# A change to a kernel

A Trainium2 kernel in Tile. Each change is traced through the code before it is run; then its result is given, and at the end why.

## The inputs

From the reference program:

~~~python
D_MODEL = 1024
BATCH = 1
SEQ = 128
DEPTH = 2
DEC_BATCH = 1
DEC_SEQ = 256
PAST_LEN = 128
GRID_W = 64
N_MIXERS = 2
N_DELTA = (DEPTH + 1) // 2
N_ATTN = DEPTH // 2
DN_DK = 128
DN_DV = 128
DN_HEADS = D_MODEL // DN_DK
DN_CONV = 3
DN_CHUNK = 64
DN_KD = DN_HEADS * DN_DK
DN_VD = DN_HEADS * DN_DV
DN_QKV = 2 * DN_KD + DN_VD
DN_PROJ = DN_QKV + DN_VD + 4 * DN_HEADS
AT_HEAD_DIM = 64
AT_HEADS = D_MODEL // AT_HEAD_DIM
AT_KV_HEADS = AT_HEADS // 4
AT_GROUPS = AT_HEADS // AT_KV_HEADS
AT_WINDOW = 128
AT_QBLK = 128
AT_PROJ = (AT_HEADS + 2 * AT_KV_HEADS) * AT_HEAD_DIM
ROPE_BASE = 10000.0
FFN_DIM = ((8 * D_MODEL // 3 + 127) // 128) * 128
FFN_CONV = 3
EPS = 1e-6
kernel_name = "hybrid_deltanet_swa_diffusion_step"
F32 = jnp.float32
_drawn_inputs = setup_inputs
def setup_inputs(seed: int = 0) -> dict:
    key = jax.random.key(seed)
    ks = jax.random.split(key, 24)
    nrm = lambda k, s, sc: jax.random.normal(k, s, F32) * sc
    D = D_MODEL
    return {
        "x_prompt": nrm(ks[0], (BATCH, SEQ, D), 1.0),
        "x_sample": nrm(ks[1], (DEC_BATCH, DEC_SEQ, D), 1.0),
        "state_delta": nrm(ks[2], (DEC_BATCH, N_DELTA, 2, DN_HEADS, DN_DK, DN_DV), 0.2),
        "cache_k": nrm(ks[3], (DEC_BATCH, N_ATTN, PAST_LEN, AT_KV_HEADS, AT_HEAD_DIM), 1.0),
        "cache_v": nrm(ks[4], (DEC_BATCH, N_ATTN, PAST_LEN, AT_KV_HEADS, AT_HEAD_DIM), 1.0),
        "c": nrm(ks[5], (DEC_BATCH, D), 1.0),
        "c_ctx": nrm(ks[6], (D,), 1.0),
        "w_ada": nrm(ks[7], (DEPTH, D, 6 * D), 0.5 * D ** -0.5),
        "b_ada": nrm(ks[8], (DEPTH, 6 * D), 0.02),
        "norm_g": 1.0 + nrm(ks[9], (DEPTH, 4, D), 0.1),
        "dn_w_in": nrm(ks[10], (N_DELTA, D, DN_PROJ), D ** -0.5),
        "dn_conv_w": nrm(ks[11], (N_DELTA, DN_CONV, DN_QKV), DN_CONV ** -0.5),
        "dn_a_log": jnp.log(jax.random.uniform(ks[12], (N_DELTA, 2, DN_HEADS), F32, 1.0, 16.0)),
        "dn_dt_bias": jax.random.uniform(ks[13], (N_DELTA, 2, DN_HEADS), F32, -4.6, -2.3),
        "dn_onorm_g": 1.0 + nrm(ks[14], (N_DELTA, DN_DV), 0.1),
        "dn_w_out": nrm(ks[15], (N_DELTA, DN_VD, D), DN_VD ** -0.5),
        "at_w_qkv": nrm(ks[16], (N_ATTN, D, AT_PROJ), D ** -0.5),
        "at_sink": nrm(ks[17], (N_ATTN, AT_HEADS), 0.5),
        "at_w_o": nrm(ks[18], (N_ATTN, AT_HEADS * AT_HEAD_DIM, D), (AT_HEADS * AT_HEAD_DIM) ** -0.5),
        "ffn_w_up": nrm(ks[19], (DEPTH, D, 2 * FFN_DIM), D ** -0.5),
        "ffn_conv_w": nrm(ks[20], (DEPTH, FFN_CONV, 2 * FFN_DIM), FFN_CONV ** -0.5),
        "ffn_conv_b": nrm(ks[21], (DEPTH, 2 * FFN_DIM), 0.02),
        "ffn_w_down": nrm(ks[22], (DEPTH, FFN_DIM, D), FFN_DIM ** -0.5),
    }
def setup_inputs(seed=0):
    import zlib
    import numpy as np
    out = dict(_drawn_inputs(seed))
    spreads = {}
    factors = {'at_sink': 8.0, 'ffn_conv_b': 5.424}
    for name, (base, spread) in spreads.items():
        noise = np.random.default_rng([zlib.crc32(name.encode()), seed]).standard_normal(out[name].shape)
        drawn = base * np.exp(spread * noise) if base else spread * noise
        out[name] = __import__('jax').numpy.asarray(drawn.astype(out[name].dtype))
    for name, factor in factors.items():
        out[name] = (out[name] * factor).astype(out[name].dtype)
    return out
~~~

## The kernel

This version passes the check below. Parts that the changes do not touch are left out, as marked.

~~~python
import math
from collections import deque
from contextlib import ExitStack
import numpy as np
import concourse.bass as bass
import concourse.bacc as bacc
import concourse.tile as tile
from concourse import mybir
from concourse.bass_utils import run_bass_kernel_spmd
F32 = mybir.dt.float32
F32R = mybir.dt.float32r
BF16 = mybir.dt.bfloat16
# ... lines 13 to 16 left out
NTOK = 384
# ... lines 18 to 31 left out
NB = 3
# ... lines 33 to 45 left out
ZD = 1
# ... lines 47 to 58 left out
class Event:
    def __init__(self):
        self.time, self.waiters = None, []
class Slots:
    def __init__(self, items=()):
        self.items = deque((i, 0.0) for i in items)
        self.waiters = []
class Task:
# ... lines 67 to 70 left out
    def prio(self):
        return self.urgency() if callable(self.urgency) else self.urgency
class Sched:
# ... lines 74 to 76 left out
        self.eng, self.start, self.cost, self.acts, self.bw, self.seq = None, 0.0, 0.0, [], 0.0, 0
        self.work = {}
    def spawn(self, gen, prio):
        t = Task(gen, prio)
        self.acts.append(lambda end: self._begin(t, end))
        return t.done
    def set(self, ev):
        self.acts.append(lambda end: self._set(ev, end))
    def put(self, slots, *items):
        for i in items:
            self.acts.append(lambda end, i=i: self._put(slots, i, end))
# ... lines 88 to 95 left out
    def dma(self, nbytes):
        self.use("Q", DQ)
        beg = max(self.start + self.cost + DL1, self.bw)
        self.bw = beg + max(DMIN, nbytes / (DBW * 1e3))
        ev = Event()
        ev.time = self.bw + DL2
        return ev
# ... lines 103 to 106 left out
        ev.time = time
# ... lines 108 to 110 left out
        ev.waiters = []
    def _put(self, slots, item, time):
        slots.items.append((item, time))
        slots.waiters.sort(key=lambda w: w[0].prio)
# ... lines 115 to 121 left out
    def _advance(self, t, val):
        granted = self.eng is not None
        while True:
# ... lines 125 to 151 left out
            if isinstance(req, Event):
                if req.time is None:
                    req.waiters.append(t)
                    return
                t.ready = max(t.ready, req.time + HOP)
            else:
                slots, n = req
                if len(slots.items) < n or any(w[0].prio <= t.prio for w in slots.waiters):
                    slots.waiters.append((t, n))
# ... lines 161 to 163 left out
    def run(self):
# ... lines 165 to 167 left out
        while True:
# ... lines 169 to 174 left out
            for t in self.pending:
                prio = t.prio
# ... lines 177 to 186 left out
class Engine:
    def __init__(self, sched, letter, eng):
        self.sched, self.letter, self.eng, self.table = sched, letter, eng, None
    def __getattr__(self, name):
        f = getattr(self.eng, name)
        def call(out, *a, lag=False, **k):
            n = math.prod(out.shape[1:])
            if self.letter == "A":
                columns = sum(w in k and not isinstance(k[w], float) for w in ("scale", "bias"))
                cost = n / 1200 + (0.155 if name == "copy" else 0.19) + 0.07 * columns + 0.19 * ("accum_out" in k)
                if name == "activation" and a[1] in TABLES and a[1] != self.table:
                    self.table, cost = a[1], cost + 1.28
            elif self.letter == "V":
                cost = n / 960 + {"scalar_tensor_tensor": 0.21, "tensor_tensor_reduce": 0.29}.get(name, 0.15)
            elif k.get("op") == ALU.pow:
                cost = 0.5 + 0.16 * n
            else:
                cost = 0.15 + n / (1000 if name == "memset" else 400)
            self.sched.use(self.letter, cost + (SAME[self.letter] if lag else 0.0))
            return f(out, *a, **k)
        return call
class Net:
    def __init__(self, ctx, tc, ins, outs):
# ... lines 210 to 212 left out
        self.s, self.mode = Sched(), (4, 4)
        self.A, self.V, self.G = (Engine(self.s, l, e) for l, e in (("A", nc.scalar), ("V", nc.vector), ("G", nc.gpsimd)))
        self.cp = ctx.enter_context(tc.tile_pool(name="const", bufs=1))
        ps = ctx.enter_context(tc.tile_pool(name="ps", bufs=1, space=bass.MemoryType.PSUM))
        self.dp = ctx.enter_context(tc.tile_pool(name="dram", bufs=1, space=bass.MemoryType.DRAM))
        banks = [ps.tile([128, 512], F32, name=f"bank{n}") for n in range(8)]
        self.pj, self.bk = Slots(banks[:3]), Slots(banks[3:])
# ... lines 220 to 222 left out
        self.x = c("x", [128, 3, D])
        self.hhi = c("hhi", [128, KD, NTOK], F32R)
        self.hlo = c("hlo", [128, KD, NTOK], F32R)
        self.raws = Slots([c(f"raw{n}", [128, 1024]) for n in range(RB)])
        self.ws = Slots([tuple(c(f"w{p}{n}", [128, 1024], F32R) for p in ("hi", "lo")) for n in range(WB)])
        self.loaded, self.wready = Slots(), Slots()
        self.junk = c("junk", [128, 512], BF16)
# ... lines 230 to 236 stand in the diff
            cost = max(0.114, n / 2400 + 0.0133) if k == 128 else n / 2400 + 0.093
        elif "tile_position" in kw:
            cost = n / 2400
        elif k == 128 and m == 128:
# ... lines 241 to 247 stand in the diff
        self.mode = mode
        self.s.use("P", cost)
    def tr(self, out, src, ident):
        self.nc.tensor.transpose(out, src, ident)
        self.pe(0.11, (4, 4))
    def dma(self, out, src):
        ev = self.s.dma(4 * math.prod(out.shape))
        self.nc.sync.dma_start(out=out, in_=src)
        return ev
    def load(self, out, src):
        yield "Q"
        ev = self.dma(out, src)
        yield ev
    def power(self, out, src, half):
        self.G.tensor_tensor(out, src, half[:, :math.prod(out.shape[1:])], op=ALU.pow)
    def t_load(self):
        while self.wsrc:
            yield from self.load_tiles(1)
    def load_tiles(self, n):
        for _ in range(n):
            raw = yield self.raws, 1
            yield "Q"
            self.s.put(self.loaded, (raw, self.dma(raw, self.wsrc.pop(0))))
    def t_split(self):
        for _ in range(self.nw):
# ... lines 273 to 277 left out
            yield from self.split(raw, *w)
# ... lines 279 to 281 left out
        if not any(item is o for o in self.once):
# ... lines 283 to 290 left out
        bank = yield (self.pj if m < 3 else self.bk), 1
# ... lines 292 to 310 left out
        self.V.tensor_tensor(lo, src, hi.bitcast(F32), op=ALU.subtract)
# ... lines 312 to 321 left out
        bank = yield self.pj, 1
# ... lines 323 to 371 left out
        csil, self.ident = c("csil", [128, 2, KD]), c("ident", [128, 128])
# ... lines 373 to 375 left out
        ev = self.dma(csil, i["c_both"])
# ... lines 377 to 379 left out
        for n, tiles in enumerate((2, 0, 2, 0, 2, 0, 0, 0)):
# ... lines 381 to 392 left out
        ev = self.dma(self.tri, i["k_tri"])
# ... lines 394 to 413 left out
        for l, n, half in self.msrc:
# ... lines 415 to 468 left out
    def mod_first(self, g):
# ... lines 470 to 472 left out
        bank = yield self.bk, 1
        for half in range(nk):
# ... lines 475 to 489 left out
        bank = yield self.bk, 1
# ... lines 491 to 495 left out
        src = bank[:, 0:4 * nk].rearrange("p (q f s) -> p q s f", q=2, s=2)
# ... lines 497 to 500 left out
        self.V.scalar_tensor_tensor(dst, dst, 1.0, gcol, op0=ALU.add, op1=ALU.mult)
# ... lines 502 to 532 left out
        ev = self.dma(self.adram[l][w].rearrange("s (f d) -> (s f) d", f=8), ab[16:32])
# ... lines 534 to 542 left out
        ev = self.dma(self.gdram[l][w].rearrange("s (f d) -> (s f) d", f=8), r)
# ... lines 544 to 551 left out
        hi, lo, one = tiles
# ... lines 553 to 589 left out
    def t_block(self, b, c):
        t, prio = self.stat[b], 1 + 0.1 * b
# ... lines 592 to 627 left out
    def t_quarter(self, b, g, c):
        s = 0 if b == 0 else 1
        yield c["shift"][1]
        bank = yield self.bk, 1
        pv = bank.rearrange("p (k t) -> p k t", k=4)
        yield "P"
        n = 8 * s + 4 * g
        one = c["shift"][0][2][:, n:n + 4].unsqueeze(2).to_broadcast([128, 4, 128])
# ... lines 636 to 649 left out
        self.V.tensor_tensor(lo, pv, hi.bitcast(F32), op=ALU.subtract)
        self.s.put(self.bk, bank)
        self.s.set(c["rg"][b][g])
    def t_first(self, b):
# ... lines 654 to 663 left out
        for g in range(2):
# ... lines 665 to 669 left out
            pv = bank.rearrange("p (k t) -> p k t", k=4)
# ... lines 671 to 713 left out
    def tm(self, act, ready, plan, l, w, tail, nxt, hook=None):
# ... lines 715 to 718 left out
        full = {k: Event() for k in uses}
# ... lines 720 to 796 left out
    def ffn(self, l, nxt):
        tc = self.tc
        with tc.tile_pool(name=f"ffn{l}", bufs=1) as pool:
# ... lines 800 to 840 left out
    def t_gates(self, bank, pool):
        i, V, A = self.i, self.V, self.A
        al, ev = self.al
# ... lines 844 to 847 left out
        bank = yield self.bk, 1
        pt = bank[:, :96].rearrange("p (b c) -> p b c", b=3)
# ... lines 850 to 863 left out
        V.tensor_scalar(x0, x, 0.0, None, op0=ALU.max)
# ... lines 865 to 868 left out
        V.tensor_scalar(z, y, 2.0, None, op0=ALU.add)
        V.reciprocal(z, z)
        V.tensor_tensor(z, z, y, op=ALU.mult)
        V.tensor_tensor(z2, z, z, op=ALU.mult)
# ... lines 873 to 875 left out
        V.scalar_tensor_tensor(q, q, 1.0, z, op0=ALU.add, op1=ALU.mult)
        V.scalar_tensor_tensor(q, q, 2.0, x0, op0=ALU.mult, op1=ALU.add)
# ... lines 878 to 884 left out
        for b in range(3):
            for d in range(2):
                self.mm(gcp[:, b, 8 * d:8 * d + 8], self.tri[:, d, :], gv[:, b, d, :], start=True, stop=True)
        self.mm(pg[:, 48:96], self.ones, g.rearrange("p b c -> p (b c)"), start=True, stop=True)
        self.gd = self.dp.tile([8, 2, NTOK], F32, name="gcdram")
# ... lines 890 to 896 left out
        V.tensor_tensor(self.ekl, tot, self.gc, op=ALU.subtract)
# ... lines 898 to 903 left out
        self.s.set(self.decays)
        for e in evs:
            yield e
        yield "Q"
        ev = self.dma(self.gd, grow)
        yield ev
        self.s.set(self.gated)
    def t_grow(self, gv, grow, d):
        bank = yield self.bk, 1
        pr = bank[:8, :NTOK].rearrange("p (b t) -> p b t", b=3)
        yield "P"
        for b in range(3):
            self.mm(pr[:, b, :], gv[:, b, d, :], self.tri[:, d, :], start=True, stop=True)
        yield "V"
        self.V.tensor_copy(grow[:, d, :], bank[:8, :NTOK])
        self.s.put(self.bk, bank)
# ... lines 920 to 956 stand in the diff
                    self.mod_goal = GOALS[0]
                if which == 0:
                    hs[h] = yield self.hslots, 1
                    hs[h]["ev"] = [Event() for _ in range(3)]
                    s.spawn(self.t_state(h, hs[h]), 5)
                bank = yield from self.fm()
                if which == 3:
                    s.spawn(self.t_z(h, bank, odone[h][0]), 4)
                else:
                    s.spawn(self.t_in(h, which, bank, hs[h]), 4)
                    if which == 2:
                        chains.append(s.spawn(self.t_chain(h, hs[h]), 1 + 0.1 * h))
            def hook():
# ... lines 970 to 972 left out
                pp = late.enter_context(tc.tile_pool(name="dn3", bufs=1))
                self.t512 = Slots([pp.tile([128, 512], F32, name=f"y{n}") for n in range(6)])
                yield "Q"
                self.load_x()
                self.lend(*[pp.tile([128, 4, 512], F32, name=f"adb{n}") for n in range(4)])
                return pp
# ... lines 979 to 1003 stand in the diff
        t["sev"] = self.dma(t["S"][:, 1, 1, :], self.i["state_delta"][1, h])
    def t_z(self, h, bank, done):
        yield self.gated
        yield "A"
        if h not in self.written:
            self.gateh.add(h)
            self.A.activation(self.oact[:, h, :], bank[:, :NTOK], AF.Silu)
            self.free_bank(bank)
            return
        self.A.activation(bank[:, :NTOK], bank[:, :NTOK], AF.Silu)
        yield "V"
        self.V.tensor_tensor(self.oact[:, h, :], self.oact[:, h, :], bank[:, :NTOK], op=ALU.mult)
        self.free_bank(bank)
        self.s.set(done)
    def t_in(self, h, which, bank, t):
# ... lines 1019 to 1021 left out
        yield from self.conv(u, bank, self.cw_dn[:, 3 * h + which, :], None)
        yield "A"
        self.A.activation(u, u, AF.Silu)
        self.s.set(t["ev"][which])
    def t_lengths(self, t, which):
        yield t["ev"][which]
        bank = yield self.bk, 1
        p = bank[:, :NTOK].rearrange("p (b t) -> p b t", b=3)
        yield "P"
        for b in range(3):
            self.tr(p[:, b, :], t["kq"][:, which, b * 128:(b + 1) * 128], self.ident)
# ... lines 1033 to 1042 left out
        bank = yield self.bk, 1
# ... lines 1044 to 1052 left out
    def t_decay(self, h, t):
        yield self.gated
        dm = t["dm"] = yield self.dms, 1
# ... lines 1056 to 1063 left out
        self.A.activation(dm, dm, AF.Exp)
    def t_chain(self, h, t):
        V, A, s = self.V, self.A, self.s
        prio = 1 + 0.1 * h
        hd = lambda a: a.rearrange("p b (d h) -> p h d b", d=2)[:, h]
        col = lambda a, d, b: a[:, b, 8 * d + h:8 * d + h + 1]
        b3 = lambda bank: bank[:, :NTOK].rearrange("p (b t) -> p b t", b=3)
        b2 = lambda bank: bank[:, :256].rearrange("p (d t) -> p d t", d=2)
        S, kt, vs, cc, rc = t["S"], t["kt"], t["vs"], t["cc"], t["rc"]
        kq = t["kq"].rearrange("p w (b t) -> p b w t", b=3)
        t["skev"] = Event()
        ld = s.spawn(self.t_decay(h, t), prio)
        lv = s.spawn(self.t_values(t), prio)
        for e in [s.spawn(self.t_lengths(t, w), prio) for w in range(2)]:
# ... lines 1078 to 1080 left out
        V.tensor_scalar(t["se"], t["ss"], EPS, None, op0=ALU.add)
        V.reciprocal(rc, t["se"])
        V.tensor_tensor(cc[:, 0], hd(self.beta), rc[:, 0:1, :].to_broadcast([128, 2, 3]), op=ALU.mult)
        V.tensor_scalar(cc[:, 1], cc[:, 0], -1.0, None, op0=ALU.mult)
        V.tensor_tensor(cc[:, 2], cc[:, 0], hd(self.ekl), op=ALU.mult)
        yield "G"
        self.power(t["sk"], t["se"][:, 0, :], self.phalf)
        self.power(t["rq"], t["se"][:, 1, :], self.mhalf)
        s.set(t["skev"])
        yield ld
        nq = yield self.nqs, 1
        N, Q, Y = nq["N"], nq["Q"], nq["Y"]
        g = yield self.bk, 2
        pgm = [g[0][:, 0:256], g[0][:, 256:512], g[1][:, 0:256]]
        yield "P"
        for b in range(3):
            self.mm(pgm[b], kq[:, b, 0, :], kq[:, b, :, :], start=True, stop=True)
        for out, w, c in ((N, 0, 1), (Q, 1, 0)):
            yield "V"
            for d in range(2):
                for b in range(3):
# ... lines 1102 to 1109 stand in the diff
        m = yield self.mains, 1
        X, Xc, R, sn = (m[n] for n in ("X", "Xc", "R", "sn"))
        def ks(step):
            bank = yield self.bk, 1
            p = b2(bank)
            yield "P"
            for d in range(2):
                b = blk[step][d]
                self.mm(p[:, d, :], kq[:, b, 0, :], S[:, b - 1, d, :], start=True, stop=True)
            yield "V"
            for d in range(2):
                b = blk[step][d]
                V.scalar_tensor_tensor(R[:, d, :], p[:, d, :], col(self.negc, d, b), vs[:, b, :], op0=ALU.mult, op1=ALU.add)
            s.put(self.bk, bank)
        yield t["sev"]
        yield from ks(1)
        bank = yield self.bk, 1
# ... lines 1127 to 1135 stand in the diff
            A.activation(Xc[:, 1, d, :], px[:, 1, d, :], AF.Copy, scale=cc[:, 2, d, blk[1][d]:blk[1][d] + 1])
        xc0 = s.spawn(self.t_context(h, t, Xc, px, sn, bank, copied), prio + 0.05)
        bank = yield self.bk, 1
        ps = b2(bank)
        yield "P"
        for d in range(2):
            self.mm(ps[:, d, :], kt[:, blk[1][d], :], Xc[:, 1, d, :], start=True, stop=True)
        yield "V"
        for d in range(2):
            V.scalar_tensor_tensor(S[:, 1 - d, d, :], S[:, d, d, :], col(self.etot, d, blk[1][d]), ps[:, d, :], op0=ALU.mult, op1=ALU.add)
        s.put(self.bk, bank)
        yield from ks(2)
        bank = yield self.bk, 1
# ... lines 1149 to 1155 stand in the diff
        yield copied
        o = yield self.norms, 1
        osb = o["osb"]
        banks = yield self.bk, 2
        po = b3(banks[0])
        pqs = banks[1].rearrange("p (b d t) -> p b d t", b=2, d=2)
        yield "P"
        for b in range(3):
            for d in range(2):
                step = 0 if b == 0 else (b if d == 0 else 3 - b)
                self.mm(po[:, b, :], Q[:, 3 * d + b, :], X[:, step, d, :], start=(d == 0), stop=(d == 1))
        for b in (1, 2):
            self.mm(pqs[:, b - 1], kq[:, b, 1, :], S[:, b - 1, :, :], start=True, stop=True)
        s.put(self.nqs, nq)
        s.spawn(self.t_main_back(xc0, m), prio)
        yield "A"
        A.copy(osb, po)
        yield "V"
        for b in (1, 2):
            for d in range(2):
                V.scalar_tensor_tensor(osb[:, b, :], pqs[:, b - 1, d, :], col(self.egc, d, b), osb[:, b, :], op0=ALU.mult, op1=ALU.add)
        s.put(self.bk, *banks)
# ... lines 1178 to 1182 left out
        V.tensor_scalar(o["rt"], o["so"], 1.0 / 128 / 128, EPS, op0=ALU.mult, op1=ALU.add)
        yield "G"
# ... lines 1185 to 1189 left out
        bank = yield self.bk, 1
        yield "P"
        for b in range(3):
            self.tr(bank[:, b * 128:(b + 1) * 128], osb[:, b, :], self.ident)
        e = yield "AV" if h not in self.gateh else "V"
        if h in self.gateh:
            if e == "A":
                yield "V"
            V.scalar_tensor_tensor(self.oact[:, h, :], bank[:, :NTOK], self.og, self.oact[:, h, :], op0=ALU.mult, op1=ALU.mult)
            s.set(self.odone[h][0])
        else:
            self.written.add(h)
            if e == "A":
                A.activation(self.oact[:, h, :], bank[:, :NTOK], AF.Copy, scale=self.og)
            else:
                V.tensor_scalar(self.oact[:, h, :], bank[:, :NTOK], self.og, None, op0=ALU.mult)
# ... lines 1206 to 1209 left out
    def t_main_back(self, ev, m):
        yield ev
        self.s.put(self.mains, m)
    def t_copy(self, out, src, bank):
        yield "V"
        self.V.tensor_copy(out, src)
    def t_context(self, h, t, Xc, px, sn, held, copied):
        yield "A"
        for d in range(2):
            self.A.activation(Xc[:, 0, d, :], px[:, 0, d, :], AF.Copy, scale=t["cc"][:, 2, d, 0:1])
        yield copied
        self.s.put(self.bk, held)
        bank = yield self.bk, 1
        yield "P"
        for d in range(2):
            self.mm(bank[:, d * 128:(d + 1) * 128], t["kt"][:, 0, :], Xc[:, 0, d, :], start=True, stop=True)
        yield "A"
        self.A.copy(sn, bank[:, :256].rearrange("p (d t) -> p d t", d=2))
        self.s.put(self.bk, bank)
# ... lines 1229 to 1241 stand in the diff
        yield "G"
        G.memset(inv, 0.0)
        G.memset(inv.rearrange("p i c -> p (i c)")[:, ::17], 1.0)
        yield ev
        yield "G"
        G.tensor_copy(X[0:24], tmp[0:24].rearrange("p j i -> p i j"))
        for r in range(15):
            if r % GR == 0:
                yield "G"
            m, c = 15 - r, r + 1
# ... lines 1252 to 1332 stand in the diff
        with tc.tile_pool(name="at", bufs=1) as pool:
            self.pool = pool
            t = lambda n, shape, dt=F32: pool.tile(shape, dt, name=n)
            self.oact = t("o", [128, KD, NTOK])
            self.amask, self.rope = t("amask", [128, 2, 384]), t("rope", [128, 2, 256])
            self.kT, self.kcT, self.kn = t("kT", [128, 2, NTOK]), t("kcT", [128, 2, 128]), t("kn", [128, 256])
            self.vt = t("vt", [128, 4, 256])
            kc, self.sink = t("kc", [128, 256]), t("sink", [128, 8, 2])
            self.xss = Slots([t(f"xs{n}", [128, NTOK]) for n in range(2)])
            self.sws = Slots([(t(f"sw{n}", [128, 256]), t(f"rc{n}", [128, 256])) for n in range(2)])
            qs = t("q", [128, 4, 512])
            self.qs = Slots([qs[:, n, :NTOK] for n in range(4)])
            ps = t("P", [128, NP * 768])
            self.Ps = Slots([dict(P=ps[:, 768 * n:768 * (n + 1)].rearrange("p (h k) -> p h k", h=2),
                                  **{k: t(f"{k}{n}", [128, 2]) for k in ("m2", "nm", "l2", "es")}) for n in range(NP)])
            self.PTs = Slots([t(f"PT{n}", [128, 384]) for n in range(4)])
            self.t512 = Slots([t(f"y{n}", [128, 512]) for n in range(6)])
            yield "Q"
# ... lines 1351 to 1355 left out
            kev, done = [Event() for _ in range(3)] + [self.inev], []
            for u in range(2):
                bank = yield from self.fm()
                kev.append(s.spawn(self.t_key(u, bank), 2))
            kev.append(s.spawn(self.t_cache(kc, e1), 3))
            yield from self.query(0, kev, done)
            ws = []
            for _ in range(2):
                w = yield self.wready, 1
                ws.append(w)
            for b in range(3):
                bank = yield self.bk, 1
                tok = slice(b * 128, (b + 1) * 128)
# ... lines 1369 to 1388 left out
        bank = yield from self.fm()
        done.append([Event() for _ in range(3)])
# ... lines 1391 to 1393 left out
        bank = yield self.bk, 1
# ... lines 1395 to 1420 left out
        bank = yield self.bk, 1
# ... lines 1422 to 1451 left out
    def t_unit(self, ti, b, q, done):
        V, A, s = self.V, self.A, self.s
# ... lines 1454 to 1456 left out
        P, m2, nm, l2, es = (w[k] for k in ("P", "m2", "nm", "l2", "es"))
# ... lines 1458 to 1474 left out
        V.tensor_tensor(es, self.sink[:, ti, :], nm, op=ALU.add)
# ... lines 1476 to 1480 left out
        V.tensor_tensor(l2, l2, es, op=ALU.add)
# ... lines 1482 to 1485 left out
        for hh in range(2):
            p = yield self.PTs, 1
            PT.append(p)
            bank = yield self.bk, 1
            yield "P"
            for kb in range(n // 128):
                c = slice(kb * 128, (kb + 1) * 128)
                self.tr(bank[:, c], P[:, hh, c], self.ident)
            if hh == 1:
                s.put(self.Ps, w)
            yield "AV"
            self.copy(p[:, :n], bank[:, :n])
            s.put(self.bk, bank)
        bank = yield self.bk, 1
# ... lines 1500 to 1502 left out
        for kb in range(nb):
            for hh in range(2):
                vc = slice((2 * u + hh) * 64, (2 * u + hh) * 64 + 64)
                self.mm(po[64 * hh:64 * hh + 64, :], self.vt[:, 0 if b == 0 else kb + 1, vc],
                        PT[hh][:, kb * 128:(kb + 1) * 128], start=(kb == 0), stop=(kb == nb - 1))
        s.put(self.PTs, *PT)
        yield "AV"
        self.copy(self.oact[:, ti, b * 128:(b + 1) * 128], po)
        s.put(self.bk, bank)
        s.set(done)
    def copy(self, out, src):
# ... lines 1514 to 1520 stand in the diff
        two = lambda a: [t for c in range(a.shape[0]) for t in pair(a[c])]
        q = two(i["at_w_q"])
        self.wsrc = [i["dn_w_ab"]] + two(i["dn_w_in"]) + two(i["dn_w_out"]) + two(i["ffn_w_up"][0]) + two(i["ffn_w_down"][0])
        self.wsrc += pair(i["at_w_k"]) + q[:1] + pair(i["at_w_v"]) + q[1:] + two(i["at_w_o"])
        self.wsrc += two(i["ffn_w_up"][1]) + two(i["ffn_w_down"][1])
        self.nw = len(self.wsrc)
        self.msrc = [(l, n, half) for l in range(2) for n in range(12) for half in range(2) if l or n > 3]
# ... lines 1528 to 1531 left out
    def main(self):
        c = self.const
        self.AB = {(l, w): Event() for l in range(2) for w in range(2) if l or w}
        self.gates = {(l, w): Event() for l in range(2) for w in range(2)}
        self.csilu, self.loadedx, self.early = Event(), Event(), Slots()
        self.abk, self.hk = [Event() for _ in range(KD)], [Event() for _ in range(KD)]
        self.adaful = Slots()
# ... lines 1539 to 1543 left out
        self.fill, self.filled = [Event() for _ in FILL], [Event() for _ in FILL]
        self.ab0 = c("ab00", [128, 2, 2, 8])
        self.ada0 = [c(f"ada{n}", [128, 4, 512]) for n in range(2)]
        self.ada = Slots()
        self.modev = Slots([c(f"modev{n}", [128, 512]) for n in range(2)])
        self.mrows = Slots([dict(m=c("mrow", [32, 4, 128]), b=c("brow", [32, 128]), g=c("grow", [32, 128]), r=c("mrow2", [32, 128]))])
        with self.tc.tile_pool(name="dn1", bufs=1) as dn1:
            yield from self.begin(dn1)
            yield from self.delta(dn1, (0, 1))
        yield from self.ffn(0, (1, 0))
        yield from self.attention((1, 1))
        yield from self.ffn(1, None)
        self.finished = True
    def begin(self, dn1):
        self.oact = dn1.tile([128, KD, NTOK], F32, name="o")
        self.tri, self.ones = dn1.tile([128, 2, 128], F32, name="tri"), dn1.tile([128, 128], F32, name="ones")
        self.decays, self.gated, self.trio, self.abread = (Event() for _ in range(4))
        with self.tc.tile_pool(name="start", bufs=1) as pool:
            t = lambda n, shape, dt=F32: pool.tile(shape, dt, name=n)
            self.slabs = Slots([t(f"first{n}", [128, 4, 512]) for n in range(3)] + self.ada0)
            self.t512 = Slots([t(f"y{n}", [128, 512]) for n in range(6)])
            self.xT, self.junk2 = t("xT", [128, KD, NTOK]), t("junk2", [128, 512])
            once = [t(f"rawf{n}", [128, 1024]) for n in range(3)], [tuple(t(f"wf{p}{n}", [128, 1024], F32R) for p in "hl") for n in range(2)]
# ... lines 1567 to 1569 left out
            self.xev = Event()
# ... lines 1571 to 1576 left out
            for m in range(NFIRST):
                self.firsts.append(Event())
# ... lines 1579 to 1583 left out
            bank = yield from self.fm()
# ... lines 1585 to 1587 left out
def _constants():
    p = np.arange(128)
    k = {}
    k["k_ident"] = np.eye(128, dtype=np.float32)
    fwd = p[:, None] <= p[None, :]
    bwd = p[:, None] >= p[None, :]
    k["k_tri"] = np.stack([fwd, bwd], 1).astype(np.float32)
    k["k_maskt"] = np.where(np.stack([fwd, bwd], 1), np.float32(0), np.float32(NEG)).astype(np.float32)
# ... lines 1596 to 1602 stand in the diff
    k["k_amask"] = am
    inv = np.power(np.float32(10000.0), -np.arange(0, 32, 2, dtype=np.float32) / np.float32(32)).astype(np.float32)
    pos = np.arange(256)
    row, col = (pos // 64).astype(np.float32), (pos % 64).astype(np.float32)
    d = p % 64
    ang = np.where(d[:, None] < 32, row[None, :], col[None, :]).astype(np.float32) * inv[d % 16][:, None]
    sgn = np.where((d % 32) < 16, -1.0, 1.0).astype(np.float32)
    k["k_rope"] = np.stack([np.cos(ang), np.sin(ang) * sgn[:, None]], 1).astype(np.float32)
    k["k_sel"] = np.stack([(p % 32 == s) for s in range(2)], 1).astype(np.float32)
    return k
def _fm(w):
    n = w.shape[1] // 128
    return w.reshape(8, 128, n, 128).transpose(2, 1, 0, 3)
def _pair(t):
    n = t.shape[0]
    return t.reshape(n // 2, 2, 128, 1024).transpose(0, 2, 1, 3).reshape(n // 2, 128, 2048)
def _tm(w):
    return w.reshape(-1, 2, 128, 1024).transpose(0, 2, 1, 3).reshape(-1, 128, 2048)
def layouts(a):
# ... lines 1622 to 1625 left out
    i["cache_k"] = a["cache_k"][0, 0].reshape(128, 256)
    i["cache_v"] = a["cache_v"][0, 0].reshape(128, 256)
    i["c_both"] = np.stack([a["c_ctx"].reshape(8, 128).T, a["c"][0].reshape(8, 128).T], 1)
    i["cols0"] = np.stack([v.reshape(8, 128).T for v in (a["b_ada"][0, :1024], a["b_ada"][0, 1024:2048], a["norm_g"][0, 0])], 1)
    i["w_ada"] = a["w_ada"].reshape(2, 2, 4, 128, 12, 512).transpose(0, 4, 1, 3, 2, 5)
    w = a["w_ada"][0][:, :2048].reshape(8, 128, 2, 8, 128)
    slabs = []
    for g0, g1 in GROUPS:
        t = w[:, :, :, g0:g1].reshape(8, 128, 256 * (g1 - g0)).transpose(1, 0, 2)
        slabs += np.split(t, g1 - g0, axis=1)
    i["w_ada0"] = np.stack([t.reshape(128, 4, 512) for t in slabs])
# ... lines 1637 to 1640 left out
    i["dn_w_in"] = _pair(np.stack([t[8 * (1, 0, 2, 3)[w_] + h] for h, w_ in DN_TILES]))
    ab = np.zeros((1024, 128), w.dtype)
# ... lines 1643 to 1683 left out
~~~

## The check

Each version is built for the chip and then run in the instruction-level simulator with its race detector on. The run must end, and the outputs must be finite and agree with the reference within bounds. A version can fail by a data race, a semaphore race, a deadlock, NaN or inf, wrong values, a read of memory that it has not written, or a refusal by the build. The simulator fills memory that was never written with NaN and refuses most reads of bytes that still belong to an earlier tile. Tile gives a tile its slot at its first write; tiles of one tag take their slots in the order in which the code first writes them, while other ready work may be reordered; a deadlock over slots is found when the kernel is built. The race detector takes semaphore waits and drains, with what follows from them, as order. Queue order serves between TensorE's matmuls and transposes, except in the row-tile case below; on another engine it does not order a compute instruction's write after an earlier compute instruction's read, whatever the distance. It also counts as data races, when nothing orders them, two engines on one PSUM bank and 32-partition quadrant, reads included; two matmuls from different row tiles of one tiling mode into one bank and quadrant; and two Pool instructions in which different Q7 cores both read or both write the same 16 partitions, the cores being counted from each operand's start partition. A wait on an engine's compute instruction covers its earlier compute instructions. Most reads of SBUF or PSUM bytes last written under another tensor's name are refused, padding included.

## Change 1, to the kernel above

~~~diff
--- before.py
+++ after.py
@@ -230,7 +230,7 @@
         self.stat = [[c(f"stat{b}{q}", [128, 5]) for q in range(2)] for b in range(3)]
     def const(self, name, shape, dtype=F32):
         return self.cp.tile(shape, dtype, name=name)
-    def mm(self, out, lhsT, rhs, **kw):
+    def mm(self, out, lhsT, rhs, share=1, **kw):
         self.nc.tensor.matmul(out, lhsT, rhs, **kw)
         n, k, m = math.prod(rhs.shape[1:]), lhsT.shape[0], math.prod(lhsT.shape[1:])
         if rhs.dtype == F32R:
@@ -241,7 +241,7 @@
             cost = 2 * max(0.112, 2 * n / 2400 + 0.003)
         else:
             cost = max(0.05, 4 * n / 2400 * (0.5 if k <= 64 or m <= 64 else 1.0))
-        self.pe(cost, (-(-k // 32), -(-m // 32)))
+        self.pe(cost / share, (-(-k // 32), -(-m // 32)))
     def pe(self, cost, mode):
         if mode != self.mode:
             cost += 0.3 if 1 in (mode[1], self.mode[1]) else 0.1
@@ -920,37 +920,41 @@
     def dn_diag_view(self, flat, d):
         v = flat.rearrange("(q r) -> q r", r=2064)[24 * d:24 * d + 24, :2048]
         return v.rearrange("q (j i) -> q j i", i=128)[:, :, 0:16]
-    def scratch(self, n):
-        return self.x.rearrange("p b d -> p (b d)")[:, n * 768:(n + 1) * 768].rearrange("p (a b) -> p a b", a=6)
+    def scratch(self, at, a, b):
+        return self.x.rearrange("p b d -> p (b d)")[:, at:at + a * b].rearrange("p (a b) -> p a b", a=a)
+    def workspace(self, n):
+        w = self.scratch(1056 * n, 12, 32)
+        return dict(w=w, Z=w[:, 0:6], W=w[:, 6:12], V1=self.scratch(1056 * n + 384, 6, 32), V2=self.scratch(1056 * n + 576, 3, 32),
+                    T=self.scratch(1056 * n + 672, 3, 64), V3=self.scratch(1056 * n + 864, 3, 64))
     def delta(self, pool, nxt):
         tc, i, s = self.tc, self.i, self.s
         with ExitStack() as late:
             inner = ExitStack()
             hp = inner.enter_context(tc.tile_pool(name="dn2", bufs=1))
             t = lambda n, shape, dt=F32: hp.tile(shape, dt, name=n)
-            self.maskt, self.mask16 = (t(n, [128, 2, 128]) for n in ("maskt", "mask16"))
+            self.maskt, self.mask16 = t("maskt", [128, 2, 128]), t("mask16", [128, 6, 32])
             self.og = t("og", [128, 1])
             self.vfs = Slots([t(f"vf{n}", [128, NTOK]) for n in range(NVF)])
-            self.dms = Slots([t(f"dm{n}", [128, 2, NTOK]) for n in range(2)] + [self.scratch(2).rearrange("p (d b) t -> p d (b t)", d=2)])
+            self.dms = Slots([t(f"dm{n}", [128, 2, NTOK]) for n in range(2)])
             heads = [dict(S=t(f"S{n}", [128, 2, 2, 128]), kq=t(f"kq{n}", [128, 2, NTOK]), kt=t(f"kt{n}", [128, 3, 128]),
                           vs=t(f"vs{n}", [128, 3, 128]), ss=t(f"ss{n}", [128, 2, 3]), se=t(f"se{n}", [128, 2, 3]),
                           rc=t(f"rc{n}", [128, 2, 3]), sk=t(f"sk{n}", [128, 3]), rq=t(f"rq{n}", [128, 3]),
                           cc=t(f"cc{n}", [128, 3, 2, 3])) for n in range(KB)]
             self.hslots = Slots(heads)
             nqs = [dict(N=t(f"N{n}", [128, 6, 128]), Q=t(f"Q{n}", [128, 6, 128]), Y=t(f"Y{n}", [128, 6, 128]),
-                        zeroed=Event(), **{k: self.dp.tile([99072], F32, name=f"{k}{n}") for k in ("nd", "td", "yd")})
+                        zeroed=Event(), nd=self.dp.tile([99072], F32, name=f"nd{n}"), zd=self.dp.tile([24576], F32, name=f"zd{n}"))
                    for n in range(NB)]
             self.nqs = Slots(nqs)
-            self.sol = Slots([{n: t(n, [48, 16, 16]) for n in ("X", "inv", "invt", "tmp")}])
-            self.Ts = Slots([self.scratch(0), self.scratch(1)])
-            self.mains = Slots()
-            mains = dict(X=self.scratch(3).rearrange("p (s d) t -> p s d t", s=3), Xc=t("Xc", [128, 2, 2, 128]),
-                         R=t("R", [128, 2, 128]), sn=t("sn", [128, 2, 128]))
+            self.sol = Slots([{n: t(n, [48, 16, 16]) for n in ("X", "inv", "tmp")}])
+            works = [self.workspace(n) for n in range(2)]
+            self.works = Slots(works)
+            self.mains = Slots([dict(X=self.scratch(2304, 6, 128).rearrange("p (s d) t -> p s d t", s=3), Xc=t("Xc", [128, 2, 2, 128]),
+                                     R=t("R", [128, 2, 128]), sn=t("sn", [128, 2, 128]))])
             self.norms = Slots([dict(osb=t(f"osb{n}", [128, 3, 128]), **{k: t(f"{k}{n}", [128, 3]) for k in ("so", "rt", "rs")})
                                 for n in range(2)])
             self.odone = odone = [[Event()] for _ in range(H)]
             self.gateh, self.written = set(), set()
-            s.spawn(self.t_zero(nqs, mains), 8)
+            s.spawn(self.t_zero(nqs, works), 8)
             hs, chains = {}, []
             for h, which in DN_TILES:
                 if which == 3 and h >= EARLYZ:
@@ -979,25 +983,23 @@
             self.ahs, self.recycle = Slots(self.hslices()), 0
             plan = [[(2 * j, hf), (2 * j + 1, hf)] for hf in (1, 0) for j in range(4)]
             yield from self.tm(self.oact, odone, plan, 0, 0, min(TAIL, 3), nxt, hook)
-    def t_zero(self, nqs, mains):
+    def t_zero(self, nqs, works):
         i = self.i
         yield "Q"
         self.dma(self.og, i["dn_onorm_g"])
         self.dma(self.maskt, i["k_maskt"])
         self.dma(self.mask16, i["k_mask16"])
-        zero = self.x[:, 2, 637:]
+        for nq in nqs:
+            yield "G"
+            self.G.memset(nq["Y"], 0.0)
+            yield "Q"
+            ev = self.dma(nq["zd"].rearrange("(p r) -> p r", p=128), nq["Y"].rearrange("p a b -> p (a b)")[:, :192])
+            yield ev
+            self.s.set(nq["zeroed"])
         yield "G"
-        self.G.memset(zero, 0.0)
-        for n in range(NB):
-            yield "Q"
-            for k in ("td", "yd"):
-                for half in range(2):
-                    ev = self.dma(nqs[n][k].rearrange("(a p r) -> a p r", a=2, r=387)[half], zero)
-            yield ev
-            self.s.set(nqs[n]["zeroed"])
-            if n == 0 and ZD:
-                yield self.gated
-        self.s.put(self.mains, mains)
+        for w in works:
+            self.G.memset(w["T"][0:32, :, 32:64], 0.0)
+            self.G.memset(w["T"][96:128, :, 0:32], 0.0)
     def t_state(self, h, t):
         yield "Q"
         self.dma(t["S"][:, 0, 0, :], self.i["state_delta"][0, h])
@@ -1102,8 +1104,9 @@
                     V.scalar_tensor_tensor(out[:, 3 * d + b, :], pgm[b][:, w * 128:(w + 1) * 128], cc[:, c, d, b:b + 1],
                                            t["dm"][:, d, b * 128:(b + 1) * 128], op0=ALU.mult, op1=ALU.mult)
             if w == 0:
-                inv = s.spawn(self.t_inverse(h, N, Y, nq, t), prio)
+                inv = s.spawn(self.t_inverse(h, N, Y, nq), prio)
         s.put(self.bk, *g)
+        s.put(self.dms, t["dm"])
         yield lv
         yield inv
         blk = ((0, 0), (1, 2), (2, 1))
@@ -1127,9 +1130,9 @@
         px = bank.rearrange("p (s d t) -> p s d t", s=2, d=2)
         yield "P"
         for d in range(2):
-            self.mm(px[:, 1, d, :], Y[:, 3 * d + blk[1][d], :], R[:, d, :], start=True, stop=True)
+            self.mm(px[:, 1, d, :], Y[:, 3 - 3 * d + blk[1][d], :], R[:, d, :], start=True, stop=True)
         for d in range(2):
-            self.mm(px[:, 0, d, :], Y[:, 3 * d, :], vs[:, 0, :], start=True, stop=True)
+            self.mm(px[:, 0, d, :], Y[:, 3 - 3 * d, :], vs[:, 0, :], start=True, stop=True)
         copied = s.spawn(self.t_copy(X[:, 0:2], px, bank), prio)
         yield "A"
         for d in range(2):
@@ -1149,7 +1152,7 @@
         px2 = b2(bank)
         yield "P"
         for d in range(2):
-            self.mm(px2[:, d, :], Y[:, 3 * d + blk[2][d], :], R[:, d, :], start=True, stop=True)
+            self.mm(px2[:, d, :], Y[:, 3 - 3 * d + blk[2][d], :], R[:, d, :], start=True, stop=True)
         yield "A"
         A.copy(X[:, 2], px2)
         s.put(self.bk, bank)
@@ -1229,13 +1232,13 @@
         yield "Q"
         ev = self.dma(self.o["state_delta_new"][:, h].rearrange("d k v -> k d v"), sn)
         yield ev
-    def t_inverse(self, h, N, Y, nq, t):
-        s, G = self.s, self.G
-        nd, td, yd = nq["nd"], nq["td"], nq["yd"]
+    def t_inverse(self, h, N, Y, nq):
+        s, G, V, A = self.s, self.G, self.V, self.A
+        nd, zd = nq["nd"], nq["zd"]
         full = lambda a: a.rearrange("(p r) -> p r", p=6)[:, :16384].rearrange("p (j i) -> j p i", i=128)
         yield from self.load(full(nd), N)
         w = yield self.sol, 1
-        X, inv, invt, tmp = (w[n] for n in ("X", "inv", "invt", "tmp"))
+        X, inv, tmp = (w[n] for n in ("X", "inv", "tmp"))
         yield "Q"
         self.dma(tmp[0:24], self.dn_diag_view(nd, 0))
         ev = self.dma(X[24:48], self.dn_diag_view(nd, 1))
@@ -1252,81 +1255,105 @@
             a, below = tmp[:, :m, :c], inv[:, c:, :c]
             G.tensor_tensor(a, X[:, c:, r:r + 1].to_broadcast([48, m, c]), inv[:, r:r + 1, :c].to_broadcast([48, m, c]), op=ALU.mult)
             G.tensor_tensor(below, below, a, op=ALU.add, lag=True)
-        G.tensor_copy(invt, inv.rearrange("p i c -> p c i"))
         yield nq["zeroed"]
         yield "Q"
-        for d in range(2):
-            a, y = (inv, invt) if d == 0 else (invt, inv)
-            sl = slice(24 * d, 24 * d + 24)
-            self.dma(self.dn_diag_view(td, d), a[sl])
-            ev = self.dma(self.dn_diag_view(yd, d), y[sl])
+        blocks = zd.rearrange("(q r c) -> q r c", r=32, c=32)
+        for e in range(2):
+            c = slice(16 * e, 16 * e + 16)
+            ev = self.dma(blocks[:, c, c], inv[e::2])
         yield ev
         s.put(self.sol, w)
-        T = yield self.Ts, 1
-        yield "Q"
-        self.dma(T, full(td))
-        ev = self.dma(Y, full(yd))
-        yield ev
-        Vs = t["dm"].rearrange("p d (b t) -> p (d b) t", b=3)
+        w = yield self.works, 1
+        Z, W, V1, V2, T, V3 = (w[n] for n in ("Z", "W", "V1", "V2", "T", "V3"))
+        yield from self.load(Z, zd.rearrange("(p r c) -> r p c", r=128, c=32))
+        flat = lambda a: a.rearrange("p a b -> p (a b)")
+        q4 = [slice(32 * m, 32 * m + 32) for m in range(4)]
+        Ts = lambda d, r, p: (Z[r, p, :] if d == 0 else W[r, 3 + p, :])
+        Ys = lambda d, r, p: (W[r, p, :] if d == 0 else Z[r, 3 + p, :])
+        yd = lambda d: slice(3 - 3 * d, 6 - 3 * d)
         prio = 1 + 0.1 * h
-        for e in [s.spawn(self.t_low(d, N, T, Y, Vs), prio) for d in range(2)]:
-            yield e
-        for n in (32, 64):
-            jobs = []
-            for d in range(2):
-                for g in range(64 // n):
-                    a, b = (2 * g, 2 * g + 1) if d == 0 else (2 * g + 1, 2 * g)
-                    jobs.append((n, d, slice(a * n, (a + 1) * n), slice(b * n, (b + 1) * n)))
-            for e in [s.spawn(self.t_high(*j, N, T, Y, Vs), prio) for j in jobs]:
-                yield e
-        s.put(self.Ts, T)
-        s.put(self.dms, t["dm"])
-    def t_low(self, d, N, T, Y, Vs):
-        b3 = lambda bank: bank[:, :NTOK].rearrange("p (a b) -> p a b", a=3)
-        q = slice(3 * d, 3 * d + 3)
-        bank = yield self.bk, 1
-        pv = b3(bank)
+        yield "V"
+        V.transpose(flat(W), flat(Z))
+        bank = yield self.bk, 1
+        pv = bank[:, :192].rearrange("p (a b) -> p a b", a=6)
+        yield "P"
+        for n in range(6):
+            for a in q4:
+                self.mm(pv[a, n, :], N[a, n, a], Ts(n // 3, a, n % 3), share=4, start=True, stop=True)
+        yield "V"
+        V.tensor_tensor(V1, pv, self.mask16, op=ALU.mult)
+        s.put(self.bk, bank)
+        bank = yield self.bk, 1
+        pz = bank[:, :192].rearrange("p (a b) -> p a b", a=6)
+        yield "P"
+        for n in range(6):
+            for a in q4:
+                l, r = (W, V1) if n < 3 else (V1, Z)
+                self.mm(pz[a, n, :], l[a, n, :], r[a, n, :], share=4, start=True, stop=True)
+        yield "V"
+        V.tensor_tensor(Z, Z, pz, op=ALU.add)
+        V.transpose(flat(W), flat(Z))
+        s.put(self.bk, bank)
+        placed = s.spawn(self.t_place(w, Y), prio)
+        jobs = ((0, q4[0], q4[1]), (1, q4[3], q4[2]), (0, q4[2], q4[3]), (1, q4[1], q4[0]))
+        bank = yield self.bk, 1
+        pv = bank[:, :96].rearrange("p (a b) -> p a b", a=3)
         yield "P"
         for p in range(3):
-            self.mm(pv[:, p, :], N[:, 3 * d + p, :], T[:, 3 * d + p, :], start=True, stop=True)
-        yield "V"
-        self.V.tensor_tensor(Vs[:, q, :], pv, self.mask16[:, d:d + 1, :].to_broadcast([128, 3, 128]), op=ALU.mult)
-        self.s.put(self.bk, bank)
-        bank = yield self.bk, 1
-        py = b3(bank)
+            for d, a, b in jobs:
+                self.mm(pv[b, p, :], N[a, 3 * d + p, b], Ts(d, a, p), share=4, start=True, stop=True)
+        yield "A"
+        A.copy(V2, pv)
+        s.put(self.bk, bank)
+        bank = yield self.bk, 1
+        pt, py = (bank[:, 96 * n:96 * n + 96].rearrange("p (a b) -> p a b", a=3) for n in range(2))
         yield "P"
         for p in range(3):
-            self.mm(py[:, p, :], Vs[:, 3 * d + p, :], Y[:, 3 * d + p, :], start=True, stop=True)
-        yield "V"
-        self.V.tensor_tensor(Y[:, q, :], Y[:, q, :], py, op=ALU.add)
-        yield "P"
+            for d, a, b in jobs[:2]:
+                self.mm(pt[b, p, :], Ys(d, b, p), V2[b, p, :], share=2, start=True, stop=True)
         for p in range(3):
-            self.tr(py[:, p, :], Y[:, 3 * d + p, :], self.ident)
-        yield "V"
-        self.V.tensor_copy(T[:, q, :], py)
-        self.s.put(self.bk, bank)
-    def t_high(self, n, d, a, b, N, T, Y, Vs):
-        q = slice(3 * d, 3 * d + 3)
-        b3 = lambda bank: bank[:, :NTOK].rearrange("p (a b) -> p a b", a=3)
-        bank = yield self.bk, 1
-        pv = b3(bank)
-        yield "P"
-        for p in range(3 * d, 3 * d + 3):
-            self.mm(pv[b, p - 3 * d, a], N[a, p, b], T[a, p, a], start=True, stop=True)
-        yield "A"
-        self.A.copy(Vs[b, q, a], pv[b, :, a])
-        self.s.put(self.bk, bank)
-        bank = yield self.bk, 1
-        py = b3(bank)
-        yield "P"
-        for p in range(3 * d, 3 * d + 3):
-            if n == 32:
-                self.mm(py[b, p - 3 * d, a], Y[b, p, b], Vs[b, p, a], start=True, stop=True)
-            self.mm(py[a, p - 3 * d, b], Vs[b, p, a], Y[b, p, b], start=True, stop=True)
-        yield "V"
-        if n == 32:
-            self.V.tensor_copy(T[b, q, a], py[b, :, a])
-        self.V.tensor_copy(Y[a, q, b], py[a, :, b])
+            for d, a, b in jobs:
+                self.mm(py[a, p, :], V2[b, p, :], Ys(d, b, p), share=4, start=True, stop=True)
+        yield "V"
+        V.tensor_copy(T[q4[1], :, 0:32], pt[q4[1]])
+        V.tensor_copy(T[q4[2], :, 32:64], pt[q4[2]])
+        out = s.spawn(self.t_off(jobs, Y, yd, py, bank), prio)
+        yield placed
+        jobs = tuple((d, slice(64 * d, 64 * d + 64), slice(64 - 64 * d, 128 - 64 * d)) for d in range(2))
+        bank = yield self.bk, 1
+        pv = bank[:, :192].rearrange("p (a b) -> p a b", a=3)
+        yield "P"
+        for p in range(3):
+            for d, a, b in jobs:
+                self.mm(pv[b, p, :], N[a, 3 * d + p, b], T[a, p, :], share=2, start=True, stop=True)
+        yield "A"
+        A.copy(V3, pv)
+        s.put(self.bk, bank)
+        yield out
+        bank = yield self.bk, 1
+        py = bank[:, :192].rearrange("p (a b) -> p a b", a=3)
+        yield "P"
+        for p in range(3):
+            for d, a, b in jobs:
+                self.mm(py[a, p, :], V3[b, p, :], Y[b, 3 - 3 * d + p, b], share=2, start=True, stop=True)
+        for d, a, b in jobs:
+            yield "AV"
+            self.copy(Y[a, yd(d), b], py[a])
+        s.put(self.bk, bank)
+        s.put(self.works, w)
+    def t_place(self, w, Y):
+        for m in range(4):
+            r = slice(32 * m, 32 * m + 32)
+            yield "AG"
+            self.copy(w["T"][r, :, 32 * (m % 2):32 * (m % 2) + 32], w["Z"][r, 0:3] if m < 2 else w["W"][r, 3:6])
+        for m in range(4):
+            r = slice(32 * m, 32 * m + 32)
+            yield "AG"
+            self.copy(Y[r, :, r], w["w"][r, 3:9])
+    def t_off(self, jobs, Y, yd, py, bank):
+        for d, a, b in jobs:
+            yield "AV"
+            self.copy(Y[a, yd(d), b], py[a])
         self.s.put(self.bk, bank)
     def attention(self, nxt):
         tc, i, s = self.tc, self.i, self.s
@@ -1514,7 +1541,7 @@
         if self.s.eng == "A":
             self.A.copy(out, src)
         else:
-            self.V.tensor_copy(out, src)
+            {"V": self.V, "G": self.G}[self.s.eng].tensor_copy(out, src)
     def run(self):
         i = self.i
         pair = lambda a: [a[:, :1024], a[:, 1024:]]
@@ -1596,7 +1623,9 @@
     half = (p // 16) % 2
     same = (p[:, None] // 32) == (p[None, :] // 32)
     mf = same & (half[:, None] == 0) & (half[None, :] == 1)
-    k["k_mask16"] = np.stack([mf.T, mf], 1).astype(np.float32)
+    m16 = np.stack([mf.T, mf], 1).reshape(4, 32, 2, 4, 32)
+    m16 = np.concatenate([m16[m, :, :, m] for m in range(4)])
+    k["k_mask16"] = np.repeat(m16, 3, axis=1).astype(np.float32)
     am = np.zeros((128, 2, 384), np.float32)
     am[:, 0, 128:256] = np.where(p[None, :] <= p[:, None], 0, NEG)
     am[:, 1, 0:128] = np.where(p[None, :] >= p[:, None], 0, NEG)
~~~

### Trace

1. The diff, hunk by hunk.
- `mm`: new `share`, which divides the modelled cost only.
- `scratch`/`workspace`: two work areas in `self.x` (Z, W, V1, V2, T, V3).
- `delta`: `mask16` becomes [128,6,32]; `dms` 3→2; `td`/`yd` become `zd` [24576]; `invt` is removed; `mains` is filled at once with X at offset 2304.
- `t_zero`: memset of Y, DMA of zeros to `zd`, memsets of two T corners; `yield self.gated` is removed.
- `t_chain`: `dm` is returned earlier; the Y index becomes `3 - 3*d`.
- `t_inverse`, `t_place`, `t_off`: 32- and 64-tile matmuls in `bk` banks, `V.transpose`, DMA from `inv[e::2]`.
- `copy`: may run on GpSimd.
- `k_mask16`: new layout.

2. Space in `x`, 3072 elements per partition. Workspace 0: w 0–383, V1 384–575, V2 576–671, T 672–863, V3 864–1055. Workspace 1: 1056–2111. X: 2304–3071. No two areas overlap and none passes 3072. Pool `dn2` shrinks, since `mask16` goes from 256 to 192 columns and `invt` is gone.

3. `zd`. The zeroing moves 128×192 = 24576 elements from Y after `G.memset(nq["Y"], 0.0)`, so all of it is written. `blocks` is 24×32×32 = 24576. For e=0, `inv[0::2]` (24 partitions) goes to `blocks[:, 0:16, 0:16]`; for e=1, `inv[1::2]` goes to the lower-right corners. The load views it as p=6, r=128, c=32, which matches Z [128,6,32]. Is a DMA source that steps two partitions in dim 0 legal? The Trainium skill, "DMA: Bandwidth & Descriptors", states that the DGE takes the partition from dim 0 and warns against partition steps in later dims. Here the step is in dim 0, and the later dims stay inside the 16×16 row. For a step of 2 in dim 0 of a DMA, the Trainium skill does not say. This item stays open and decides nothing.

4. Who writes T and Y before they are read? T[0:32, :, 32:64] and T[96:128, :, 0:32] come from the memsets. `t_place` writes m=0 columns 0:32, m=1 32:64, m=2 0:32, m=3 32:64. `V.tensor_copy` writes T[32:64, :, 0:32] and T[64:96, :, 32:64]. That covers all eight blocks, and `yield placed` precedes the read. Y is zeroed whole; later heads rewrite the same blocks, so the zero triangles persist. `w["w"][r, 3:9]` is Z[3:6] then W[0:3], which puts d=1 in Y[0:3] and d=0 in Y[3:6], agreeing with `3 - 3*d`. The readers of `x` in `begin` are left out, so whether the earlier memsets meet live data is not traced.

5. GpSimd. The `"AG"` copies touch Z, W, T and Y, all in SBUF; PSUM sources use `"AV"`. The T copy and the Y copy for one m start at the same partition, so the same cores serve them. The whole-tile memset of Y uses other cores for partitions 32–127, but the chain memset → zero DMA to `zd` → block DMA → load of Z → transpose → copy carries waits between them.

6. Removed waits. `dm` is no longer reused as `Vs`; its last readers are the `scalar_tensor_tensor` lines before `s.put(self.dms, t["dm"])`. With `yield self.gated` gone, X is still written only in `t_chain`, after `yield ld`, whose task begins with `yield self.gated`. `works` and `sol` are each returned on the path that takes them, and banks are taken one at a time, so the printed lines show no slot cycle.

7. First two matmul groups. `self.mm(pv[a, n, :], N[a, n, a], Ts(...))`: row tile a writes quadrant a, for n=0, 3, 5 alike. Four row tiles share the bank, each in its own quadrant. `pz[a, n, :]` has the same pattern. All 128×192 values are written before `V.tensor_tensor` reads them, with one PSUM input each. Every matmul has start and stop set, so cleared bits lose nothing. These are clean.

8. Third group, `pv[b, p, :]` with operands at a. The jobs give row→quadrant q0→q1, q3→q2, q2→q3, q1→q0 for p=0, 1, 2. Each quadrant has one row tile. Earlier writers of that bank lie behind the VectorE or ScalarE read that freed it, which the new matmuls wait on.

9. Fourth group, one bank: `pt, py = (bank[:, 96 * n:96 * n + 96]...)`, so pt is columns 0–95 and py is columns 96–191.
- `self.mm(pt[b, p, :], Ys(d, b, p), V2[b, p, :])` over `jobs[:2]`: row q1→quadrant q1, row q2→quadrant q2, for p=0, 1, 2.
- `self.mm(py[a, p, :], V2[b, p, :], Ys(d, b, p))` over all jobs: row q1→q0, row q2→q3, row q3→q2, row q0→q1.

Quadrant q2 receives row tile q2 (pt) and then row tile q3 (py, third job, p=0). Quadrant q1 receives row tile q1 and then row tile q0. All have K=32, M=32, one tiling mode. Does any wait separate them? Both loops sit under one `yield "P"` with nothing between them. The py matmuls read V2, written by the single `A.copy(V2, pv)`, and Z/W, written by VectorE earlier; those producers precede the pt matmuls too, so no wait follows from a pt matmul. Tile gives two TensorE instructions queue order only, and the check does not accept that across row tiles. The Trainium skill, "PSUM — Partial Sum Buffer", states that different row tiles may not reach one bank at once and that a different address in the same bank and quadrant still collides, so the disjoint columns do not help. The removed `t_high` had both of its matmuls into `py` on rows b. This is a conflict for every head.

10. Remaining places. The 64 level: `pv[b]` rows 0:64→partitions 64:128 and the reverse; `py[a]` likewise; one row tile per quadrant. `t_off` on ScalarE beside the VectorE reads of pt shares a bank, and Tile serialises two engines on one bank within a tensor. `V.transpose` works on 32×32 blocks, and [128,192] divides evenly. `k_mask16` comes out as 128×2×32, repeated to 128×6×32, which matches the tile.

11. Weighing. The conflict of step 9 follows from printed lines, needs no particular schedule, and is met in the first head's inverse, before any output is compared. The stepped DMA of step 3 could be refused at build, which would come earlier, but nothing shown supports a refusal. The forecast is a data race on a PSUM bank between row tiles.

Verdict before the run: it fails with a data race (chance of passing: 8 in 100).

### Result

The version failed with a data race.

~~~text
PsumBankConflict: PSUM bank conflict (core 0): PE WRITE(bank5_68) and the earlier PE WRITE(bank5_68) both use PSUM bank 5, partitions 64-95, and nothing orders them: the earlier instruction is PE instruction #573 and engine PE is only synchronized with PE instructions through #565. PSUM collision: two Tensor Engine matmuls from different row tiles (stationary operands at SBUF partitions 64 and 96, tiling mode 32x32) write the same PSUM bank quadrant (partitions 64-95 and 64-95) without ordering. The PE array runs different row tiles of one tiling mode concurrently; on trn2 this is NRT error 1004 (PSUM_COLLISION) at 4 or more fp32 columns per matmul and silently wrong sums at 1-2 columns.
Prior Instruction I-1334 :  PE Matmult out=[dt.float32@bank5_68_set+32832:[[512, 32], [1, 32]]] in=[dt.float32@x_71_set+197248:[[3072, 32], [1, 32]], dt.float32@x_71_set+196768:[[3072, 32], [1, 32]]] start_tensor_calc=True stop_tensor_calc=True tile_size=(32, 32) tile_position=(64, 64) 
Current Instruction I-1337 :  PE Matmult out=[dt.float32@bank5_68_set+32864:[[512, 32], [1, 32]]] in=[dt.float32@x_71_set+295104:[[3072, 32], [1, 32]], dt.float32@x_71_set+295488:[[3072, 32], [1, 32]]] start_tensor_calc=True stop_tensor_calc=True tile_size=(32, 32) tile_position=(96, 64) 
~~~

## Trying a fix

Step 9 found this. I-1334 is `pt` at p=2 (row tile 64, column 64); I-1337 is `py` at p=0, third job (row tile 96, column 96), both on partitions 64-95 of bank 5. Giving `pt` and `py` separate banks leaves one row tile per quadrant.

~~~diff
--- before.py
+++ after.py
@@ -1306,6 +1306,6 @@
         A.copy(V2, pv)
         s.put(self.bk, bank)
-        bank = yield self.bk, 1
-        pt, py = (bank[:, 96 * n:96 * n + 96].rearrange("p (a b) -> p a b", a=3) for n in range(2))
+        banks = yield self.bk, 2
+        pt, py = (bank[:, :96].rearrange("p (a b) -> p a b", a=3) for bank in banks)
         yield "P"
         for p in range(3):
@@ -1318,5 +1318,6 @@
         V.tensor_copy(T[q4[1], :, 0:32], pt[q4[1]])
         V.tensor_copy(T[q4[2], :, 32:64], pt[q4[2]])
-        out = s.spawn(self.t_off(jobs, Y, yd, py, bank), prio)
+        s.put(self.bk, banks[0])
+        out = s.spawn(self.t_off(jobs, Y, yd, py, banks[1]), prio)
         yield placed
         jobs = tuple((d, slice(64 * d, 64 * d + 64), slice(64 - 64 * d, 128 - 64 * d)) for d in range(2))
~~~

In its own bank `pt` has row tile q1 on quadrant q1 and q2 on q2; `py` has one row tile per quadrant. The pair is taken at once from five banks while none is held, so no new slot cycle appears. A hidden fault is the larger risk: Pool copies and memsets starting at partitions 32, 64 or 96 use other Q7 cores than whole-tile Pool instructions, perhaps without a wait. The odds are about even. Chance of passing: 52 in 100.

The patched version passed the check.

The run confirms that separate banks for `pt` and `py` end the conflict and that the second bank brings no slot deadlock; the patched version was not run on a chip. The patch cures the fault and gives up only the packing into one bank: this step now takes two of the five `bk` banks. The Pool hazard that the forecast feared was not reported.

## Why change 1 failed

The rule comes from the message and from the Trainium skill, "PSUM — Partial Sum Buffer": different row tiles of one tiling mode must not write one bank and quadrant unordered, disjoint columns included. Before the change, both matmuls of a `t_high` task into `py` took their operands on rows b, so they shared a row tile. A chip would be harmed too: at 32 fp32 columns the skill page gives error 1004 when such writes overlap (not run).

The trace in hindsight. Step 9 decided it, and it holds. Step 6 says too much with "banks are taken one at a time": that holds for the requests in `t_inverse` as changed, but `t_chain` has `g = yield self.bk, 2` and `banks = yield self.bk, 2`; no deadlock was reported. The open doubt of step 3 is settled for the build and the simulator: `inv[e::2]` was accepted and the patched version passed; its behaviour on a chip is not run. The second pair of step 9, rows q1 and q0 in quadrant q1, is gone in the patched version too. Step 6 is also inexact about X: `X[:, 0:2]` is written by `t_copy`, which `t_chain` spawns after `yield ld`, so the order that it names still holds. Step 4 left the readers of `x` in `begin` open, since those lines are left out.

To carry over. When a change packs several groups of tiled matmuls into one PSUM bank, list for each matmul the start partition of its operands and the quadrant of its output. Two different row tiles of one tiling mode on one bank and quadrant need separate banks, separate quadrants, or a wait or an explicit drain between them, even at disjoint columns.
